# A change to a kernel

A Trainium2 kernel in raw Bass. Each change is traced through the code before it is run; then its result is given, and at the end why.

## The inputs

From the reference program:

~~~python
D_MODEL = 1024
BATCH = 1
SEQ = 512
DEPTH = 2
N_MIXERS = 2
N_MLSTM_LAYERS = (DEPTH + N_MIXERS - 1) // N_MIXERS
N_ATTN_LAYERS = DEPTH // N_MIXERS
MLSTM_HEADS = 4
MLSTM_QK_DIM = D_MODEL // (2 * MLSTM_HEADS)
MLSTM_V_DIM = D_MODEL // MLSTM_HEADS
MLSTM_CHUNK = 128
MLSTM_N_GATES = 4 * MLSTM_HEADS
MLSTM_IN_WIDTH = 2 * MLSTM_HEADS * MLSTM_QK_DIM + 2 * D_MODEL + MLSTM_N_GATES
FGATE_BIAS_LO = 3.0
FGATE_BIAS_HI = 6.0
ATTN_HEAD_DIM = 64
ATTN_Q_HEADS = D_MODEL // ATTN_HEAD_DIM
ATTN_KV_HEADS = 4
ATTN_GROUP = ATTN_Q_HEADS // ATTN_KV_HEADS
WINDOW = 128
ATTN_BLOCK = 128
ATTN_IN_WIDTH = (ATTN_Q_HEADS + 2 * ATTN_KV_HEADS) * ATTN_HEAD_DIM
ROPE_THETA = 10000.0
D_FF = -(-(8 * D_MODEL) // (3 * 256)) * 256
EPS = 1e-6
N_HEADS_A = 8
HEAD_DIM_A = 64
KV_LATENT = 256
IDX_HEADS = 8
IDX_DIM = 64
TOPK_MAX = 256
Q_BLOCK = 128
SSM_D_INNER = 1024
SSM_HEADS = 16
SSM_HEAD_DIM = SSM_D_INNER // SSM_HEADS
SSM_GROUPS = 2
SSM_STATE = 128
SSM_CONV = 4
SSM_CHUNK = 128
def setup_inputs(seed=0):
    out = dict(first_inputs(seed))
    for name, value in second_inputs(seed + 1).items():
        if name != "x":
            out[name + "_2"] = value
    return out
def setup_inputs(seed=0):
    import zlib
    import numpy as np
    out = dict(_drawn_inputs(seed))
    spreads = {}
    factors = {'attn_sink': 8.0,
     'l0_kv_norm_2': 8.0,
     'l0_ssm_norm_2': 2.859,
     'l0_ffn_norm_2': 3.407,
     'l1_conv_norm_2': 2.698,
     'l1_ffn_norm_2': 6.102,
     'final_norm_2': 2.826}
    for name, (base, spread) in spreads.items():
        noise = np.random.default_rng([zlib.crc32(name.encode()), seed]).standard_normal(out[name].shape)
        drawn = base * np.exp(spread * noise) if base else spread * noise
        out[name] = __import__('jax').numpy.asarray(drawn.astype(out[name].dtype))
    for name, factor in factors.items():
        out[name] = (out[name] * factor).astype(out[name].dtype)
    return out
~~~

## The kernel

This version passes the check below. Parts that the changes do not touch are left out, as marked.

~~~python
from contextlib import ExitStack
import numpy as np
import concourse.bass as bass
from concourse import mybir
F32 = mybir.dt.float32
F32R = mybir.dt.float32r
BF16 = mybir.dt.bfloat16
I32 = mybir.dt.int32
ALU = mybir.AluOpType
ACT = mybir.ActivationFunctionType
AX_X = mybir.AxisListType.X
ds = bass.ds
P = 128
S = 512
NT = S // P
D = 1024
KD = D // P
# ... lines 18 to 23 left out
AH, AKV, AHD, WINDOW = 16, 4, 64, 128
NHA, HDA, LAT, TOPK = 8, 64, 256, 128
SH, SHD, SN, SG = 16, 64, 128, 2
DOWN_KTS = ((0, 8), (8, 8), (16, 6))
def build(nc, A, out):
    def rows(w, kt0, nk, c0, n):
        return w[kt0 * P:(kt0 + nk) * P, c0:c0 + n].rearrange("(k p) n -> p k n", p=P)
    panels, groups = [], []
    first_panel, first_group = {}, {}
    def stage(name):
        first_panel[name], first_group[name] = len(panels), len(groups)
    def panel(w, c0, kts=((0, KD),), engine="act", parts=None):
        for kt0, nk in kts:
            pieces = parts or [(0, c0, PW)]
            panels.append((nk, [(dst, n, rows(w, kt0, nk, src, n)) for dst, src, n in pieces]))
# ... lines 39 to 75 left out
    for j in range(4):
        parts = []
        for t in (2 * j, 2 * j + 1):
            for half in range(2):
                head = 8 * (t // 4) + 4 * half + t % 4
                parts.append(((t % 2) * P + half * AHD, head * AHD, AHD))
# ... lines 82 to 87 left out
    panel(w, 0, engine="dve", parts=[(0, o_ik, HDA), (HDA, o_ik, HDA), (P, o_iw, NHA), (P + 32, o_dt, SH)])
# ... lines 89 to 93 left out
    stage("s_q")
# ... lines 95 to 99 left out
    stage("s_z")
# ... lines 101 to 117 left out
    group_panel, n = [], 0
    for k, _ in groups:
        group_panel.append(n)
# ... lines 121 to 136 left out
    emptied = {"act": 0, "dve": 0, "gate": 0}
    for g, (_, e) in enumerate(groups):
        if e in emptied:
            emptied[e] += 1
            drained_at[g] = (e, emptied[e])
    for name, norm in OUT_NORM.items():
        for c in range(D // PW):
            drained_at[first_group[name] + c] = ("stream", 4 * norm + c + 1)
    for j in range(6):
        drained_at[first_group["s_xbc"] + j] = ("conv", 2 * j + 2)
    for name in FFN:
        for j in range(NPAIR):
            drained_at[first_group[name + "_up"] + 2 * j + 1] = ("unit", unit_of[name] + j + 1)
    ctx = ExitStack()
    with ctx:
        def sem(name):
            return ctx.enter_context(nc.semaphore(name))
        base = (nc.sbuf_base + 63) // 64 * 64
        top = nc.sbuf_usable_end
        ctx.enter_context(nc.sbuf_tensor("slab", [P, (top - base) // 4 - 32], F32))
        cursor = [base]
        def put(name, shape, dt=F32):
            size = int(np.prod(shape[1:])) * (2 if dt == BF16 else 4)
            t = nc.alloc_sbuf_tensor_at(name, shape, dt, offset=cursor[0])
            cursor[0] = (cursor[0] + size + 63) // 64 * 64
            assert cursor[0] <= top, (name, cursor[0] - top)
            return t
        xT = put("xT", [P, KD, S])
        xn_at = cursor[0]
        xn_hi = put("xn_hi", [P, KD, S], F32R)
        xn_lo = put("xn_lo", [P, KD, S], F32R)
        w_raw = [put(f"w_raw{i}", [P, 8, PW]) for i in range(2)]
# ... lines 169 to 174 stand in the diff
        ones = put("ones", [P, P])
        cols = put("cols", [P, 98])
        cols2 = put("cols2", [P, 84])
        eps_col = put("eps_col", [P, 1])
        half_col = put("half_col", [P, 4])
        small = put("small", [P, 64])
        fin_r = small[:, 48:48 + NT]
        arena = cursor[0]
        a_hi = put("a_hi", [P, KF, S], F32R)
        a_lo = put("a_lo", [P, KF, S], F32R)
        cursor[0] = arena
        x_tok = put("x_tok", [P, NT, D])
        wrow = put("wrow", [98, P])
        wrow2 = put("wrow2", [84, P])
        cursor[0] = arena
        o_tok = put("o_tok", [P, NT, D])
        cursor[0] = xn_at
        fin_x = put("fin_x", [P, KD, S])
        cursor[0] = (top - 6 * 1024) // 64 * 64
        n4_w = put("n4_w", [P, 2, S])
        n4_sum = put("n4_sum", [P, S])
        cursor[0] = arena
        m_sw = [put(f"m_sw{i}", [P, 2, 1280]) for i in range(2)]
        m_qT = put("m_qT", [P, MH, S])
        m_kT = put("m_kT", [P, MH, S])
        m_v = put("m_v", [P, NT, MH, MDV + 1])
        m_oT = put("m_oT", [P, KD, S])
        m_row = put("m_row", [36, 5, S])
        m_sel = put("m_sel", [100, 2 * MH, P], F32R)
        m_col = put("m_col", [P, NT, 2, 36])
        m_hs = put("m_hs", [P, 2, NT, MDV])
        m_bg = put("m_bg", [36, 2])
        m_max = put("m_max", [100, S], F32R)
        m_pd = [put(f"m_pd{i}", [P, 640]) for i in range(2)]
        cursor[0] = arena
        w_q = put("w_q", [P, AH, S], F32R)
        w_khi = put("w_khi", [P, AKV, S], F32R)
        w_klo = put("w_klo", [P, AKV, S], F32R)
        w_v = put("w_v", [P, NT, AKV * AHD])
        w_o = put("w_o", [P, NT, AH * AHD])
        w_mask = put("w_mask", [P, 3 * P])
        w_sink = put("w_sink", [P, AH])
        w_rcol = put("w_rcol", [P, NT])
        w_st = put("w_st", [P, 96])
        w_t1 = put("w_t1", [P, 4, S])
        w_tail = cursor[0]
        w_raw2 = put("w_raw2", [P, 4, S])
        w_t2 = put("w_t2", [P, S])
        w_cos = put("w_cos", [P, S])
        w_sin = put("w_sin", [P, S])
        w_ang = put("w_ang", [P, S])
        w_int = put("w_int", [P, S], I32)
        w_perm = put("w_perm", [P, P])
        w_freq = put("w_freq", [P, 1])
        w_sign = put("w_sign", [P, 1])
        cursor[0] = w_tail
        w_sc = [put(f"w_sc{i}", [P, 4, 3 * P]) for i in range(2)]
        w_pt = [put(f"w_pt{i}", [P, 3, P]) for i in range(2)]
        cursor[0] = arena
        s_xbc = put("s_xbc", [P, 12, S])
        s_row = put("s_row", [48, 3, S])
        s_run = put("s_run", [48, 1280])
        s_col = put("s_col", [P, NT, 2, 48])
        s_iw = put("s_iw", [P, NT, 48])
# ... lines 239 to 244 stand in the diff
        s_mask = put("s_mask", [P, NT, S])
        s_tail = cursor[0]
        s_iq = put("s_iq", [P, NHA, S], F32R)
        s_ikhi = put("s_ikhi", [P, S], F32R)
        s_iklo = put("s_iklo", [P, S], F32R)
        s_relu = put("s_relu", [P, 2, S])
        cursor[0] = s_tail
        s_ckv = put("s_ckv", [P, 2, S])
        s_uk = put("s_uk", [P, 2, NHA * HDA])
        s_uv = put("s_uv", [P, 2, NHA * HDA])
        s_acc = put("s_acc", [P, 2, S])
        cursor[0] = s_tail
        s_z = put("s_z", [P, KD, S])
        s_sel = put("s_sel", [112, SH, P], F32R)
        s_sum = put("s_sum", [112, 1280], F32R)
        s_selc = put("s_selc", [P, SH])
        s_identb = put("s_identb", [P, P], BF16)
# ... lines 262 to 268 stand in the diff
        ya_lo = put("ya_lo", [P, 4, S], F32R)
        s_dec = [put(f"s_dec{i}", [P, 1280]) for i in range(2)]
        s_std = put("s_std", [P, 2, S])
        assert cursor[0] <= s_tail
        cursor[0] = xn_at
        s_xdt = put("s_xdt", [P, NT, D])
        s_cb = put("s_cb", [P, SG, 1280])
        cursor[0] = arena
        c_hi = put("c_hi", [P, KD, S], F32R)
        c_lo = put("c_lo", [P, KD, S], F32R)
        c_gate = put("c_gate", [P, 2, S])
        c_u = put("c_u", [P, 2, S])
        c_acc = put("c_acc", [P, 2, S])
        c_r2 = put("c_r2", [P, S])
        w_names = dict(sc=w_sc, pt=w_pt, v=w_v, o=w_o, st=w_st)
        bank = ctx.enter_context(nc.psum_tensor("bank", [P, 8, 512], F32))
        SUM = 7
        SCORE_BANKS = (0, 1, 6, 7)
        w_landed = [sem(f"w_landed{i}") for i in range(2)]
        hi_split = sem("hi_split")
        lo_split = sem("lo_split")
        w_used = sem("w_used")
        x_upd = sem("x_upd")
        sq_done = sem("sq_done")
        sq_added = sem("sq_added")
        sq_paired = sem("sq_paired")
        sq_summed = sem("sq_summed")
        sum_closed = sem("sum_closed")
        std_done = sem("std_done")
        t_ready = sem("t_ready")
        t_hi = sem("t_hi")
        t_lo = sem("t_lo")
        drained = {"act": sem("drained_act"), "dve": sem("drained_dve"), "stream": x_upd, "unit": t_ready,
                   "gate": sem("gate_scaled")}
        silu_done = sem("silu_done")
        up_read = sem("up_read")
        bg_in = sem("bg_in")
        dve_chain = sem("dve_chain")
        act_chain = sem("act_chain")
# ... lines 308 to 339 left out
        m_hsum = sem("m_hsum")
        m_ss = sem("m_ss")
        m_ms = sem("m_ms")
        m_rs = sem("m_rs")
        m_hn = sem("m_hn")
        m_rel = sem("m_rel")
        m_turn = sem("m_turn")
        w_par = sem("w_par")
        w_consts = sem("w_consts")
        w_ready = sem("w_ready")
        w_arg = sem("w_arg")
        w_trig = sem("w_trig")
        w_rawd = sem("w_rawd")
        w_rot = sem("w_rot")
        w_rope = sem("w_rope")
        w_factor = sem("w_factor")
        w_fturned = sem("w_fturned")
        w_qkhi = sem("w_qkhi")
        w_qklo = sem("w_qklo")
        def attention_sems(x):
            return {n: sem(f"{x}_{n}") for n in ("scores", "masked", "negmax", "expd", "esink", "turned", "pt_dve",
                                                 "pt_act", "pv", "out")}
        w_sem = attention_sems("w")
        w_quads = []
        for c, g in [(c, 2 * half + i) for half in range(2) for c in range(NT) for i in range(2)]:
                k0, k1 = max(c - 1, 0) * P, min(c + 2, NT) * P
                w_quads.append(dict(c=c, k0=k0, n=k1 - k0, mask=w_mask[:, k0 - (c - 1) * P:k1 - (c - 1) * P],
                                    o=4 * g * AHD, sink=w_sink[:, 4 * g:4 * g + 4],
                                    v=[g * AHD] * 4,
                                    qk=[[(w_q[:, 4 * g + i, c * P:(c + 1) * P], k[:, g, k0:k1]) for k in (w_khi, w_klo)]
                                        for i in range(4)]))
        s_sem = attention_sems("s")
# ... lines 372 to 384 stand in the diff
        c_sems = {n: sem("c_" + n) for n in ("u", "acc", "first")}
        g_end = first_group["f3_down"] + 3
        fin_bank = [4, 5, 6, 2 * ((g_end + 1) % 2), 2 * ((g_end + 1) % 2) + 1, 2 * (g_end % 2), 2 * (g_end % 2) + 1, 4]
        def weight(n, k):
            i = 8 * (n + (n > 4)) + k
            return cols[:, i:i + 1]
        AT_ONCE = (0,)
        def spaced(n):
            return n - sum(1 for a in AT_ONCE if a < n)
        def q_head(r, t, half):
            tile = 2 * (r - 1) + t
            return 8 * (tile // 4) + 4 * half + tile % 4
        chained = {"dve": 0, "act": 0, "pool": 0}
        chain_sem = {"dve": dve_chain, "act": act_chain, "pool": pool_chain}
        def link(eng, who, ins):
            chained[who] += 1
            ins.then_inc(chain_sem[who], 1)
            eng.wait_ge(chain_sem[who], chained[who])
        NPAR = 16 * 16
        block = ctx.enter_context(nc.Block())
        @block.sync
        def _(sp):
            sp.dma_start(x_tok[:], A["x"].rearrange("b (t p) d -> p (b t) d", p=P)).then_inc(x_in, 16)
            def load(n):
                if n >= 2:
                    sp.wait_ge(lo_split, n - 1)
                nk, pieces = panels[n]
                for dst, cnt, src in pieces:
                    sp.dma_start(w_raw[n % 2][:, 0:nk, dst:dst + cnt], src).then_inc(w_landed[n % 2], 16)
            def load_ffn(name):
                wg, wu, wd, _ = FFN[name]
                n = first_panel[name + "_up"]
# ... lines 417 to 445 left out
        def _(pe):
# ... lines 447 to 452 left out
            def products(n, nk, kt0, rhs, g, first=True, last=True, unit=None):
                pe.wait_ge(lo_split, n + 1)
                hi, lo, b = w_hi[n % 2], w_lo[n % 2], 2 * (g % 2)
                for k in range(nk):
# ... lines 457 to 459 left out
                    for t in range(2):
                        o, c = bank[:, b + t, :], slice(t * P, (t + 1) * P)
# ... lines 462 to 464 left out
                mm.then_inc(w_used, 1)
            def products_by_token(n, g):
                pe.wait_ge(lo_split, n + 1)
                hi, lo, b = w_hi[n % 2], w_lo[n % 2], 2 * (g % 2)
                for rt in range(NT):
                    o, c = bank[:, b + rt // 2, (rt % 2) * PW:(rt % 2 + 1) * PW], slice(rt * P, (rt + 1) * P)
# ... lines 471 to 474 left out
                mm.then_inc(w_used, 1)
            def project(name, count, unit=None, by_token=False):
                for i in range(count):
                    g = first_group[name] + i
                    wait_pair(g)
                    if by_token:
                        products_by_token(group_panel[g], g)
                    else:
                        products(group_panel[g], KD, 0, xn, g, unit=unit if i == 0 else None)
# ... lines 484 to 497 left out
            def out_proj(name, norm, rhs, unit, kts=((0, KD),)):
                for c in range(D // PW):
                    g = first_group[name] + c
                    wait_pair(g)
                    for i, (kt0, nk) in enumerate(kts):
                        products(group_panel[g] + i, nk, kt0, rhs, g, i == 0, i == len(kts) - 1,
                                 unit=unit if c == 0 else None)
            def ffn(name):
# ... lines 506 to 510 left out
                def half(j, i, first=False):
# ... lines 512 to 519 left out
                    for k in range(KD):
                        if i == 0:
                            pe.wait_ge(t_lo, unit_of[f"n{norm}"] + k + 1)
                        for t in range(2):
                            o, c = bank[:, b + t, :], slice(t * P, (t + 1) * P)
# ... lines 525 to 527 left out
                    mm.then_inc(w_used, 1)
                half(0, 0, first=True)
                norm_sum(norm)
                half(0, 1)
                with pe.Fori(1, NPAIR) as j:
                    half(j, 0)
                    half(j, 1)
# ... lines 535 to 537 left out
                with pe.Fori(0, 2) as c:
                    for i in range(6):
# ... lines 540 to 550 left out
                        for k in range(nk):
                            xh, xl = a_hi[:, kt0 + k, :], a_lo[:, kt0 + k, :]
                            for t in range(2):
                                o, cc = bank[:, b + t, :], slice(t * P, (t + 1) * P)
# ... lines 555 to 557 left out
                        mm.then_inc(w_used, 1)
# ... lines 559 to 634 left out
            def attention(quads, m, q, before=None):
                NQ = len(quads)
                def scores(Q):
# ... lines 638 to 640 left out
                    for i in range(4):
# ... lines 642 to 644 left out
                        for a, b in u["qk"][i]:
                            mm = pe.matmul(bank[:, SCORE_BANKS[i], 0:u["n"]], a, b, start=b is u["qk"][i][0][1],
                                           stop=b is u["qk"][i][-1][1])
# ... lines 648 to 688 left out
            def window_attention():
# ... lines 690 to 707 left out
                for j in range(4):
                    g = first_group["a_q"] + j
                    wait_pair(g)
                    products(group_panel[g], KD, 0, xn, g)
# ... lines 712 to 728 left out
            def sparse_and_scan():
# ... lines 730 to 737 left out
                pe.wait_ge(q["rows"], 5)
                pe.wait_ge(q["iwc"], 1)
                for t in range(NT):
                    pe.transpose(bank[:, 6, (2 * t) * 48:(2 * t + 1) * 48], s_row[:, 1, t * P:(t + 1) * P], ident[0:48, 0:48])
                    mm = pe.transpose(bank[:, 6, (2 * t + 1) * 48:(2 * t + 2) * 48], s_run[:, OFF[t]:OFF[t] + P],
                                      ident[0:48, 0:48])
                mm.then_inc(q["colt"], 1)
                pe.wait_ge(drained["dve"], drained_at[first_group["s_iq"] + 1][1])
                for i, (c, h) in enumerate(INDEX):
                    if i >= 2:
                        pe.wait_ge(q["relu"], i - 1)
                    n = (c + 1) * P
                    a = s_iq[:, h, c * P:(c + 1) * P]
                    pe.matmul(bank[:, 4 + i % 2, 0:n], a, s_ikhi[:, 0:n], start=True, stop=False)
                    pe.matmul(bank[:, 4 + i % 2, 0:n], a, s_iklo[:, 0:n], start=False, stop=True).then_inc(q["il"], 1)
                pe.wait_ge(q["cold"], 2)
                pe.wait_ge(q["sq"], 1)
                for t in range(2):
                    mm = pe.matmul(bank[:, 6, :], ones[:], sq[:, t, :], start=t == 0, stop=t == 1)
                mm.then_inc(q["sum"], 1)
                project("s_q", 2)
                pe.wait_ge(q["relu"], len(INDEX))
                pe.wait_ge(q["par"], 16 * 6)
                pe.wait_ge(q["norm"], 2)
                for i in range(8):
                    if i >= 2:
                        pe.wait_ge(q["kvd"], i - 1)
                    for kk in range(2):
                        a, b = (s_uk[:, kk, i * P:(i + 1) * P], s_ckv[:, kk, :]) if i < 4 else \
                               (s_ckv[:, kk, (i - 4) * P:(i - 3) * P], s_uv[:, kk, :])
                        mm = pe.matmul(bank[:, 4 + i % 2, :], a, b, start=kk == 0, stop=kk == 1)
                    mm.then_inc(q["kv"], 1)
                project("s_xbc", 6)
                project("s_z", 4)
                g = first_group["s_out"]
                wait_pair(g)
# ... lines 774 to 780 stand in the diff
                for k in range(KD):
                    if k >= 2:
                        pe.wait_ge(q["xd"], k - 1)
                    for t in range(NT):
                        mm = pe.transpose(bank[:, k % 2, t * P:(t + 1) * P], s_xbc[:, k, t * P:(t + 1) * P], ident[:])
                    mm.then_inc(q["xt"], 1)
                    gr, j = k // NT, k % NT
                    if k >= 2:
                        pe.wait_ge(q["cbc"], k - 1)
                    pe.matmul(bank[:, 2 + k % 2, 0:S - j * P], s_xbc[:, KD + gr, j * P:(j + 1) * P],
                              s_xbc[:, KD + SG + gr, j * P:S], start=True, stop=True).then_inc(q["cbm"], 1)
                pe.wait_ge(q["cbc"], SG * NT)
                pe.wait_ge(q["xd"], KD)
                pe.wait_ge(q["sel"], SH + 3)
                def spread(h):
                    for i, parts in enumerate((((0, 0),), ((1, 0), (3, 384)), ((2, 0),))):
                        x = 3 * h + i
                        if x >= 4:
                            pe.wait_ge(q["dec"], x - 3)
                        for j, o in parts:
                            n = S - j * P
                            pe.matmul(bank[:, x % 4, o:o + n], s_sel[:, h, :], s_sum[:, OFF[j]:OFF[j] + n],
                                      start=True, stop=False)
                            mm = pe.matmul(bank[:, x % 4, o:o + P], s_identb[:], s_trib[:], start=False, stop=True)
                        mm.then_inc(q["bc"], 1)
                def head(h):
                    t, pb = h // 2, 64 * (h % 2)
                    if h % 2 == 0 and t >= 2:
                        pe.wait_ge(q["yd"], t - 1)
                    pe.wait_ge(q["g"], h + 1)
                    for j in range(NT):
                        mm = pe.matmul(bank[pb:pb + 64, 4 + t % 2, j * P:S], s_xdt[:, j, h * SHD:(h + 1) * SHD],
                                       s_dec[h % 2][:, OFF[j]:OFF[j] + S - j * P], start=j == 0, stop=j == NT - 1)
                    mm.then_inc(q["y"], 1)
                def sum_y(t):
                    pe.wait_ge(q["ysq"], t + 1)
                    pe.matmul(bank[:, 7 if t < 4 else 6, :], ones[:], sq[:, t % 2, :], start=t % 4 == 0, stop=t % 4 == 3)\
                      .then_inc(q["ysum"], 1)
# ... lines 819 to 826 left out
                pe.wait_ge(q["yroot"], 2)
                out_proj("s_out", 6, lambda k: (ya_hi[:, k, :], ya_lo[:, k, :]) if k < 4 else xn(k - 4),
                         unit_of["s_a"], kts=((0, 6), (6, 6)))
            def short_conv():
                for j in range(12):
                    g = first_group["c_in"] + j
                    wait_pair(g)
                    products(group_panel[g], KD, 0, xn, g, unit=unit_of["n6"] if j == 0 else None)
# ... lines 835 to 880 left out
        def _(act):
            def split_hi(n):
                act.wait_ge(w_landed[n % 2], landed_at[n])
                if n >= 2:
                    act.wait_ge(w_used, n - 1)
                nk = panels[n][0]
                act.activation(w_hi[n % 2][:, 0:nk, :], w_raw[n % 2][:, 0:nk, :], ACT.Copy).then_inc(hi_split, 1)
# ... lines 888 to 890 left out
            def wait_group(g):
                act.wait_ge(w_used, group_panel[g] + groups[g][0])
            def pair(g):
                return bank[:, 2 * (g % 2):2 * (g % 2) + 2, :]
            def unit_hi(u, dst):
                act.wait_ge(t_ready, u + 1)
                act.activation(dst, tmp[:, u % 2, :], ACT.Copy).then_inc(t_hi, 1)
# ... lines 898 to 916 left out
            def weighted_units(n, last, beside=False):
                if not beside:
                    act.wait_ge(w_used, last + 1)
# ... lines 920 to 924 left out
            def ffn(name):
# ... lines 926 to 928 left out
                def pairs(j, first=False):
                    act.wait_ge(w_landed[n % 2], j * 16 + (landed_at[n] + 16))
                    act.wait_ge(w_used, j * 2 + (n + 1))
                    act.activation(w_hi[n % 2][:], w_raw[n % 2][:], ACT.Copy).then_inc(hi_split, 1)
# ... lines 933 to 937 left out
                    act.activation(a_hi[:, ds(j * 2, 2), :], tmp[:], ACT.Copy).then_inc(t_hi, 1)
                    act.wait_ge(w_landed[(n + 1) % 2], j * 16 + (landed_at[n + 1] + 16))
                    act.wait_ge(w_used, j * 2 + (n + 2))
                    act.activation(w_hi[(n + 1) % 2][:], w_raw[(n + 1) % 2][:], ACT.Copy).then_inc(hi_split, 1)
# ... lines 942 to 960 left out
            def mlstm():
                norm(0)
                split_hi(1)
                for j in range(2):
                    g = first_group["m_q"] + j
                    wait_group(g)
                    act.activation(m_qT[:, 2 * j:2 * j + 2, :], pair(g), ACT.Copy, scale=float(MDK) ** -0.5)\
                       .then_inc(drained["act"], 1)
                    next_hi(group_panel[g])
                g = first_group["m_g"]
                wait_group(g)
                for d in range(2):
                    r = slice(32 * d, 32 * d + MH)
                    link(act, "act", act.activation(m_row[r, 0, :], bank[r, 2 * (g % 2) + 1, :], ACT.Abs, bias=m_bg[r, 1:2]))
                act.nop().then_inc(m_abs, 1)
                for d in range(2):
                    r = slice(32 * d, 32 * d + MH)
                    link(act, "act", act.activation(m_row[r, 0, :], m_row[r, 0, :], ACT.Exp, scale=-1.0))
                for d in range(2):
                    r = slice(32 * d, 32 * d + MH)
                    act.activation(m_row[r, 0, :], m_row[r, 0, :], ACT.Ln, bias=1.0).then_inc(m_soft, 1)
                next_hi(group_panel[g])
                for j in range(2):
                    g = first_group["m_k"] + j
                    wait_group(g)
                    act.activation(m_kT[:, 2 * j:2 * j + 2, :], pair(g), ACT.Copy).then_inc(drained["act"], 1)
                    next_hi(group_panel[g])
                for j in range(4):
                    next_hi(group_panel[first_group["m_v"] + j])
                for j in range(4):
# ... lines 991 to 993 left out
                    next_hi(group_panel[g])
# ... lines 995 to 1034 left out
            def attention(quads, m, q):
# ... lines 1036 to 1047 left out
                def copy(e):
# ... lines 1049 to 1053 left out
                    act.activation(m["pt"][e % 2][:, 0:nb, :], bank[:, 2 + e % 2, 0:u["n"]].rearrange("p (j t) -> p j t", t=P),
                                   ACT.Copy).then_inc(q["pt_act"], 1)
# ... lines 1056 to 1065 left out
            def turn_out(unit, count, hi):
                for k in range(count):
                    act.wait_ge(t_ready, unit + k + 1)
                    act.activation(hi[:, k, :], bank[:, k % 2, :], ACT.Copy).then_inc(t_hi, 1)
            def window_attention():
                act.wait_ge(w_used, first_panel["a_k"])
# ... lines 1072 to 1074 left out
                def turned_hi(r):
                    for t in range(2):
                        slot = 2 * (r % 2) + t
                        act.wait_ge(w_rope, 2 * r + t + 1)
                        for half in range(2):
                            rows = slice(64 * half, 64 * half + 64)
                            if r == 0:
                                for out_rows in (slice(0, 64), slice(64, 128)):
                                    last = act.activation(w_khi[out_rows, 2 * t + half, :], w_t1[rows, slot, :], ACT.Copy)
                            else:
                                last = act.activation(w_q[rows, q_head(r, t, half), :], w_t1[rows, slot, :], ACT.Copy)
                        last.then_inc(w_qkhi, 1)
                def raw_pair(g, r):
# ... lines 1088 to 1090 left out
                    for t in range(2):
                        ins = act.activation(w_raw2[:, 2 * (r % 2) + t, :], bank[:, 2 * (g % 2) + t, :], ACT.Copy)
# ... lines 1093 to 1097 left out
                    next_hi(group_panel[g])
# ... lines 1099 to 1114 left out
            def sparse_and_scan():
# ... lines 1116 to 1127 left out
                r = slice(32, 48)
# ... lines 1129 to 1133 left out
                for j in range(2):
                    g = first_group["s_iq"] + j
                    wait_group(g)
                    for half in range(2):
                        rows = slice(64 * half, 64 * half + 64)
                        last = act.activation(s_iq[rows, 4 * j + half:4 * j + 4:2, :], pair(g)[rows], ACT.Copy)
                    last.then_inc(q["iq"], 1)
                    next_hi(group_panel[g])
# ... lines 1142 to 1149 left out
                for kk in range(2):
                    act.dma_start(s_uv[:, kk, :].rearrange("p (h d) -> p h d", h=NHA),
# ... lines 1152 to 1154 left out
                act.activation(sq[:], pair(g), ACT.Square).then_inc(q["sq"], 1)
                act.activation(s_ckv[:], pair(g), ACT.Copy).then_inc(drained["act"], 1)
                next_hi(group_panel[g])
                act.wait_ge(q["sum"], 1)
                act.activation(rstd[:], bank[:, 6, :], ACT.Sqrt, bias=eps_col[:, 0:1], scale=1.0 / LAT).then_inc(q["std"], 1)
                for j in range(2):
                    g = first_group["s_q"] + j
                    wait_group(g)
                    act.activation(s_qT[:, 2 * j:2 * j + 2, :], pair(g), ACT.Copy).then_inc(drained["act"], 1)
                    act.wait_ge(drained["act"], drained_at[g][1])
                    act.nop().then_inc(q["q"], 1)
                    next_hi(group_panel[g])
                for i in range(8):
                    act.wait_ge(q["kv"], i + 1)
                    dst = s_kT[:, i, :] if i < 4 else s_v[:, i - 4, :]
                    act.activation(dst, bank[:, 4 + i % 2, :], ACT.Copy).then_inc(q["kvd"], 1)
                act.wait_ge(q["score"], len(INDEX))
                for j in range(6):
                    g = first_group["s_xbc"] + j
                    wait_group(g)
                    if j >= 1:
                        act.wait_ge(q["silu"], 2 * j)
                    for t in range(2):
                        k = 2 * j + t
                        act.activation(s_acc[:, t, :], pair(g)[:, t, :], ACT.Identity, scale=cols2[:, 36 + k:37 + k],
                                       bias=cols2[:, 48 + k:49 + k]).then_inc(q["tap"], 1)
                    next_hi(group_panel[g])
                    for t in range(2):
                        k = 2 * j + t
                        act.wait_ge(q["conv"], k + 1)
                        act.activation(s_xbc[:, k, :], s_acc[:, t, :], ACT.Silu).then_inc(q["silu"], 1)
                for j in range(4):
                    g = first_group["s_z"] + j
# ... lines 1188 to 1193 stand in the diff
                    gr, j = i // NT, i % NT
                    act.wait_ge(q["cbm"], i + 1)
                    act.activation(s_cb[:, gr, OFF[j]:OFF[j] + S - j * P], bank[:, 2 + i % 2, 0:S - j * P], ACT.Copy)\
                       .then_inc(q["cbc"], 1)
                def decays(h):
                    if h >= 2:
                        act.wait_ge(q["y"], h - 1)
                    for i, parts in enumerate((((0, 0),), ((1, 0), (3, 384)), ((2, 0),))):
                        x = 3 * h + i
                        act.wait_ge(q["bc"], x + 1)
                        for j, o in parts:
                            n = S - j * P
                            last = act.activation(s_dec[h % 2][:, OFF[j]:OFF[j] + n], bank[:, x % 4, o:o + n], ACT.Exp,
                                                  bias=s_col[:, j, 1, 32 + h:33 + h])
                        last.then_inc(q["dec"], 1)
                def square_y(t):
                    act.wait_ge(q["gz"], t + 1)
                    if t >= 2:
                        act.wait_ge(q["ysum"], t - 1)
                    act.activation(sq[:, t % 2, :], s_xbc[:, t, :], ACT.Square).then_inc(q["ysq"], 1)
                decays(0)
                for h in range(SH):
                    if h + 1 < SH:
                        decays(h + 1)
                    if h % 2 and h >= 3:
                        square_y(h // 2 - 1)
                square_y(KD - 1)
                act.wait_ge(q["ysum"], KD)
                for gr in range(SG):
                    act.activation(s_std[:, gr, :], bank[:, 7 - gr, :], ACT.Sqrt, bias=eps_col[:, 0:1],
                                   scale=1.0 / (SHD * SH // SG)).then_inc(q["yroot"], 1)
                for k in range(KD):
# ... lines 1226 to 1232 left out
            def short_conv():
                for j in range(4):
# ... lines 1235 to 1238 left out
                    act.activation(c_gate[:], pair(g), ACT.Copy).then_inc(drained["act"], 1)
                    next_hi(group_panel[g])
                    if j == 0:
                        root(6)
                    next_hi(group_panel[g] + 1)
                    for t in range(2):
                        unit_hi(unit_of["c_h"] + 2 * j + t, c_hi[:, 2 * j + t, :])
                    next_hi(group_panel[g] + 2)
# ... lines 1247 to 1280 left out
        def _(dve):
# ... lines 1282 to 1289 left out
            def wait_group(g):
                dve.wait_ge(w_used, group_panel[g] + groups[g][0])
# ... lines 1292 to 1334 left out
            def ffn(name):
# ... lines 1336 to 1339 left out
                def pairs(j, first=False):
# ... lines 1341 to 1346 left out
                    dve.wait_ge(w_used, j * 2 + (n + 1))
                    dve.tensor_tensor(sq[:], pair(g), factor, ALU.mult).then_inc(drained["gate"], 1)
                    dve.wait_ge(w_used, j * 2 + (n + 2))
# ... lines 1350 to 1377 left out
            def mlstm():
# ... lines 1379 to 1395 left out
                rr = [slice(32 * d, 32 * d + MH) for d in range(2)]
# ... lines 1397 to 1402 left out
                link(dve, "dve", dve.engine_nop())
                dve.engine_nop().then_inc(drained["dve"], 1)
# ... lines 1405 to 1407 left out
                next_lo(group_panel[g])
# ... lines 1409 to 1425 left out
                for j in range(4):
# ... lines 1427 to 1430 left out
                    next_lo(group_panel[g])
# ... lines 1432 to 1450 left out
                def numerator(h, i):
# ... lines 1452 to 1468 left out
                    dve.engine_nop().then_inc(m_rel, 1)
# ... lines 1470 to 1480 left out
                def turn(h):
# ... lines 1482 to 1491 left out
                    dve.engine_nop().then_inc(m_rel, 1)
# ... lines 1493 to 1575 left out
            def window_attention():
# ... lines 1577 to 1624 left out
                def turned_lo(r):
                    for t in range(2):
                        slot = 2 * (r % 2) + t
                        dve.wait_ge(w_qkhi, 2 * r + t + 1)
                        for half in range(2):
                            rows, across = slice(64 * half, 64 * half + 64), slice(64 - 64 * half, 128 - 64 * half)
                            if r == 0:
                                kv = 2 * t + half
                                for out_rows in (rows, across):
                                    last = dve.tensor_tensor(w_klo[out_rows, kv, :], w_t1[rows, slot, :],
                                                             w_khi[rows, kv, :].bitcast(F32), ALU.subtract)
                            else:
                                head = q_head(r, t, half)
                                last = dve.tensor_tensor(w_q[across, head, :], w_t1[rows, slot, :],
                                                         w_q[rows, head, :].bitcast(F32), ALU.subtract)
# ... lines 1640 to 1678 left out
            def sparse_and_scan():
                q = s_sems
                def iq_lo(j):
                    g = first_group["s_iq"] + j
                    dve.wait_ge(q["iq"], j + 1)
                    for half in range(2):
                        rows, across = slice(64 * half, 64 * half + 64), slice(64 - 64 * half, 128 - 64 * half)
                        heads = slice(4 * j + half, 4 * j + 4, 2)
                        last = dve.tensor_tensor(s_iq[across, heads, :], pair(g)[rows], s_iq[rows, heads, :].bitcast(F32),
# ... lines 1688 to 1697 left out
                dve.engine_nop().then_inc(q["row"], 1)
                next_lo(group_panel[g])
# ... lines 1700 to 1702 left out
                r = slice(32, 48)
# ... lines 1704 to 1707 left out
                dve.tensor_tensor(s_row[r, 1, :], s_row[r, 1, :], s_row[r, 2, :], ALU.add).then_inc(q["rows"], 1)
                dve.wait_ge(q["rows"], 1)
                link(dve, "dve", dve.tensor_scalar(s_row[r, 2, :], s_row[r, 1, :], s_par[r, 2:3], -1.0, ALU.mult, ALU.mult))
                for j in range(NT):
                    n = S - j * P
                    dve.tensor_tensor_scan(s_run[r, OFF[j]:OFF[j] + n], ones[r, 0:1].to_broadcast([16, n]), s_row[r, 2, j * P:S],
                                           0.0, ALU.mult, ALU.add).then_inc(q["rows"], 1)
# ... lines 1715 to 1717 left out
                dve.tensor_scalar(s_iw[:], bank[:, 6, 0:NT * 48].rearrange("p (t c) -> p t c", t=NT),
                                  float(NHA) ** -0.5 * float(HDA) ** -0.5, None, ALU.mult).then_inc(q["iwc"], 1)
# ... lines 1720 to 1746 left out
                dve.engine_nop().then_inc(q["picked"], 1)
# ... lines 1748 to 1761 left out
                for j in range(2):
                    some_picks(6)
                    next_lo(first_panel["s_q"] + j)
                some_picks(6)
                for j in range(6):
# ... lines 1767 to 1781 left out
                    next_lo(group_panel[g])
                    some_picks(3)
                dve.wait_ge(q["silu"], 12)
                dve.tensor_copy(s_identb[:], ident[:]).then_inc(q["sel"], 1)
                link(dve, "dve", dve.tensor_tensor(s_selc[:], ident[:, 32:32 + SH], ident[:, 96:96 + SH], ALU.add))
                for h in range(SH):
                    dve.tensor_scalar(s_sel[:, h, :], ones[0:112, :], s_selc[0:112, h:h + 1], None, ALU.mult)\
                       .then_inc(q["sel"], 1)
                dve.wait_ge(q["sumz"], 1)
                dve.wait_ge(q["rows"], 5)
                link(dve, "dve", dve.tensor_copy(s_sum[32:48, :], s_run[32:48, :]))
                dve.tensor_tensor(s_sum[96:112, :], s_run[32:48, :], s_sum[32:48, :].bitcast(F32), ALU.subtract)\
                   .then_inc(q["sel"], 1)
                for j in range(4):
                    next_lo(first_panel["s_z"] + j)
# ... lines 1797 to 1799 left out
                wait_group(first_group["s_z"] + 3)
                attention(s_quads, s_names, s_sem)
                turn_out(unit_of["s_a"], 4, ya_hi, ya_lo)
                for k in range(KD):
                    dve.wait_ge(q["xt"], k + 1)
                    dve.tensor_tensor(s_xdt[:, :, k * P:(k + 1) * P].rearrange("p t (h n) -> p t h n", h=2),
                                      bank[:, k % 2, :].rearrange("p (t h n) -> p t h n", t=NT, h=2),
                                      s_col[:, :, 0, 32 + 2 * k:34 + 2 * k].unsqueeze(3).to_broadcast([P, NT, 2, SHD]),
                                      ALU.mult).then_inc(q["xd"], 1)
                def decayed(h):
                    gr = h // (SH // SG)
                    dve.wait_ge(q["dec"], 3 * h + 3)
                    if h == 0:
                        dve.wait_ge(q["cbc"], SG * NT)
                    dve.tensor_tensor(s_dec[h % 2][:], s_dec[h % 2][:], s_cb[:, gr, :], ALU.mult).then_inc(q["g"], 1)
                def gate(t):
                    dve.wait_ge(q["y"], 2 * t + 2)
                    dve.scalar_tensor_tensor(out=s_xbc[:, t, :], in0=s_xbc[:, t, :], scalar=s_par[:, 8 + t:9 + t],
                                             in1=bank[:, 4 + t % 2, :], op0=ALU.mult, op1=ALU.add).then_inc(q["yd"], 1)
                    dve.wait_ge(q["yd"], t + 1)
                    dve.tensor_tensor(s_xbc[:, t, :], s_xbc[:, t, :], s_z[:, t, :], ALU.mult).then_inc(q["gz"], 1)
# ... lines 1821 to 1826 left out
                dve.wait_ge(q["yroot"], 2)
                link(dve, "dve", dve.reciprocal(s_std[:], s_std[:]))
                dve.wait_ge(q["gz"], KD)
                u = unit_of["s_y"]
                for k in range(KD + 1):
                    if k < KD:
                        dve.wait_ge(t_lo, u + k - 1)
                        dve.scalar_tensor_tensor(out=tmp[:, (u + k) % 2, :], in0=s_xbc[:, k, :],
                                                 scalar=cols[:, 88 + k:89 + k], in1=s_std[:, k // 4, :],
# ... lines 1836 to 1844 left out
            def short_conv():
                for j in range(4):
                    g = first_group["c_in"] + 3 * j
                    next_lo(group_panel[g])
# ... lines 1849 to 1859 left out
                    next_lo(group_panel[g] + 1)
# ... lines 1861 to 1883 left out
                    next_lo(group_panel[g] + 2)
# ... lines 1885 to 1920 left out
        def _(pool):
# ... lines 1922 to 1955 left out
                        link(pool, "pool", pool.tensor_tensor(rstd[:], rstd[:], sq[:, 0, :], ALU.add))
                        pool.tensor_tensor(rstd[:], rstd[:], sq[:, 1, :], ALU.add).then_inc(sq_added, 1)
                    if double:
                        pool.wait_ge(n4_sq, c + 1)
                        if c == 0:
                            pool.tensor_tensor(n4_sum[:], n4_w[:, 0, :], n4_w[:, 1, :], ALU.add).then_inc(n4_added, 1)
                        else:
                            pool.wait_ge(n4_added, c)
                            link(pool, "pool", pool.tensor_tensor(n4_sum[:], n4_sum[:], n4_w[:, 0, :], ALU.add))
                            pool.tensor_tensor(n4_sum[:], n4_sum[:], n4_w[:, 1, :], ALU.add).then_inc(n4_added, 1)
            mlstm()
            add_squares(1)
            add_squares(2)
            pool.wait_ge(sum_closed, 3)
            link(pool, "pool", pool.memset(w_mask[:], 0.0))
            w = w_mask[:, 0:P]
            pool.affine_select(out=w, in_=w, compare_op=ALU.is_ge, fill=-BIG, base=0,
                               pattern=[[1, P]], channel_multiplier=-1)
            w = w_mask[:, 2 * P:3 * P]
            pool.affine_select(out=w, in_=w, compare_op=ALU.is_ge, fill=-BIG, base=0,
                               pattern=[[-1, P]], channel_multiplier=1).then_inc(w_consts, 1)
            add_squares(3)
            add_squares(4, double=True)
            q = s_sems
            pool.wait_ge(n4_scaled, 1)
            pool.memset(s_run[:], 0.0)
            pool.memset(s_mask[:, 0, 0:P], 0.0)
            link(pool, "pool", pool.memset(s_row[:], 0.0))
            pool.engine_nop().then_inc(q["zero"], 1)
            for c in range(NT):
                if c:
                    pool.wait_ge(q["score"], NHA * c)
# ... lines 1988 to 1998 stand in the diff
        "mlstm_norm_w", "mlstm_w_out", "attn_w_in", "attn_sink", "attn_w_out", "ffn_w_in", "ffn_w_out",
        "l0_attn_norm_2", "l0_in_w_2", "l0_kv_norm_2", "l0_w_uk_2", "l0_w_uv_2", "l0_conv_w_2", "l0_conv_b_2",
        "l0_dt_bias_2", "l0_A_log_2", "l0_D_2", "l0_ssm_norm_2", "l0_out_w_2", "l0_ffn_norm_2",
        "l0_w_gate_2", "l0_w_up_2", "l0_w_down_2", "l1_conv_norm_2", "l1_in_w_2", "l1_conv_w_2",
        "l1_out_w_2", "l1_ffn_norm_2", "l1_w_gate_2", "l1_w_up_2", "l1_w_down_2", "final_norm_2"]
def layout(inputs):
    arrays = {name: np.ascontiguousarray(inputs[name]) for name in _INS}
    arrays["l0_w_uk_2"] = np.ascontiguousarray(arrays["l0_w_uk_2"].transpose(2, 0, 1))
    arrays["l0_D_cols"] = np.ascontiguousarray(np.repeat(arrays.pop("l0_D_2").reshape(KD, 2).T, SHD, axis=0))
    half = AHD // 2
    freq = np.float32(10000.0) ** (-np.arange(half, dtype=np.float32) / np.float32(half))
    arrays["inv_freq"] = np.tile(freq.astype(np.float32), P // half).reshape(P, 1)
    return arrays
def kernel(**inputs):
    import concourse.bacc as _bacc
    from concourse.bass_utils import run_bass_kernel_spmd as _run
    nc = _bacc.Bacc("TRN2", target_bir_lowering=False, num_devices=1)
    arrays, args = {}, {}
    for name, a in layout(inputs).items():
        arrays[f"in_{name}_dram"] = a
        args[name] = nc.dram_tensor(f"in_{name}_dram", a.shape, mybir.dt.from_np(a.dtype), kind="ExternalInput").ap()
    out = nc.dram_tensor("out_0_dram", (1, S, D), F32, kind="ExternalOutput").ap()
    build(nc, args, out)
    r = _run(nc, [arrays], core_ids=[0])
    return r.results[0]["out_0_dram"]
~~~

## The check

Each version is built for the chip and then run in the instruction-level simulator with its race detector on. The run must end, and the outputs must be finite and agree with the reference within bounds. A version can fail by a data race, a semaphore race, a deadlock, NaN or inf, wrong values, a read of memory that it has not written, or a refusal by the build. The simulator fills memory that was never written with NaN and refuses most reads of bytes that still belong to an earlier tile. The race detector takes semaphore waits and drains, with what follows from them, as order. Queue order serves between TensorE's matmuls and transposes, except in the row-tile case below; on another engine it does not order a compute instruction's write after an earlier compute instruction's read, whatever the distance. It also counts as data races, when nothing orders them, two engines on one PSUM bank and 32-partition quadrant, reads included; two matmuls from different row tiles of one tiling mode into one bank and quadrant; and two Pool instructions in which different Q7 cores both read or both write the same 16 partitions, the cores being counted from each operand's start partition. A wait on an engine's compute instruction covers its earlier compute instructions. Most reads of SBUF or PSUM bytes last written under another tensor's name are refused, padding included.

## Change 1, to the kernel above

~~~diff
--- before.py
+++ after.py
@@ -169,6 +169,7 @@
         w_hi = [put(f"w_hi{i}", [P, 8, PW], F32R) for i in range(2)]
         w_lo = [put(f"w_lo{i}", [P, 8, PW], F32R) for i in range(2)]
         sq = put("sq", [P, 2, S])
+        tmp_at = cursor[0]
         tmp = put("tmp", [P, 2, S])
         rstd = put("rstd", [P, S])
         ident = put("ident", [P, P])
@@ -239,6 +240,7 @@
         s_par = put("s_par", [P, 16])
         s_st = put("s_st", [P, 96])
         s_m8 = put("s_m8", [P, 8])
+        q_at = cursor[0]
         s_qT = put("s_qT", [P, NHA // 2, S])
         s_kT = put("s_kT", [P, NHA // 2, S])
         s_v = put("s_v", [P, NT, NHA * HDA])
@@ -262,7 +264,11 @@
         s_trib = put("s_trib", [P, P], BF16)
         cursor[0] = xn_at
         s_sc = [put(f"s_sc{i}", [P, 4, S]) for i in range(2)]
+        s_q = put("s_q", [P, NHA, S])
+        assert cursor[0] <= xn_at + 32 * 1024
+        cursor[0] = tmp_at
         s_pt = [put(f"s_pt{i}", [P, NT, P]) for i in range(2)]
+        cursor[0] = q_at
         s_o = put("s_o", [P, NT, NHA * HDA])
         cursor[0] = s_tail - 32 * 1024
         ya_hi = put("ya_hi", [P, 4, S], F32R)
@@ -372,13 +378,13 @@
         s_names = dict(sc=s_sc, pt=s_pt, v=s_v, o=s_o, st=s_st)
         s_quads = [dict(c=c, k0=0, n=(c + 1) * P, mask=s_mask[:, c, 0:(c + 1) * P], o=q * 256,
                         v=[(4 * q + i) * HDA for i in range(4)],
-                        qk=[[(s_qT[64 * (i % 2):64 * (i % 2) + 64, 2 * q + i // 2, c * P:(c + 1) * P],
-                              s_kT[64 * (i % 2):64 * (i % 2) + 64, 2 * q + i // 2, 0:(c + 1) * P])] for i in range(4)])
+                        qk=[[(s_q[:, 4 * q + i, c * P:(c + 1) * P], s_kT[:, 2 * q + i // 2, 0:(c + 1) * P])]
+                            for i in range(4)])
                    for c in range(NT) for q in range(2)]
         s_sems = {n: sem("s_" + n) for n in (
             "par", "zero", "sq", "sum", "std", "raw", "norm", "ik", "iq", "q", "kv", "kvd", "row", "iwt", "iwc", "il",
             "relu", "score", "causal", "picked", "soft", "bexp", "rows", "colt", "cold", "tap", "conv", "silu", "xt",
-            "xd", "sumz", "cbm", "cbc", "sel", "bc", "dec", "tri", "g", "y", "yd", "gz", "ysq", "ysum", "yroot", "z")}
+            "xd", "sumz", "qz", "cbm", "cbc", "sel", "bc", "dec", "tri", "g", "y", "yd", "gz", "ysq", "ysum", "yroot", "z")}
         drained["conv"] = s_sems["conv"]
         OFF = [0, 512, 896, 1152]
         INDEX = [(c, h) for c in range(1, NT) for h in range(NHA)]
@@ -774,7 +780,8 @@
                 wait_pair(g + 1)
                 pe.wait_ge(q["std"], 1)
                 pe.wait_ge(q["kvd"], 8)
-                pe.wait_ge(q["q"], 2)
+                pe.wait_ge(q["qz"], 2)
+                pe.wait_ge(q["q"], 4)
                 attention(s_quads, s_names, s_sem)
                 turn_out(s_o, unit_of["s_a"], 4, s_sem["out"], len(s_quads))
                 pe.wait_ge(q["silu"], 12)
@@ -1188,6 +1195,9 @@
                     wait_group(g)
                     act.activation(s_z[:, 2 * j:2 * j + 2, :], pair(g), ACT.Silu).then_inc(drained["act"], 1)
                     next_hi(group_panel[g])
+                for half in range(2):
+                    rows = slice(64 * half, 64 * half + 64)
+                    act.activation(s_q[rows, half::2, :], s_qT[rows], ACT.Copy).then_inc(q["q"], 1)
                 attention(s_quads, s_names, s_sem)
                 turn_out(unit_of["s_a"], 4, ya_hi)
                 for i in range(SG * NT):
@@ -1988,11 +1998,16 @@
                 w = s_mask[:, c, c * P:(c + 1) * P]
                 pool.affine_select(out=w, in_=w, compare_op=ALU.is_ge, fill=-BIG, base=0,
                                    pattern=[[-1, P]], channel_multiplier=1).then_inc(q["causal"], 1)
+            last_z = first_group["s_z"] + 3
             pool.wait_ge(q["silu"], 12)
             pool.memset(s_sum[:].bitcast(F32), 0.0).then_inc(q["sumz"], 1)
             link(pool, "pool", pool.memset(s_trib[:], 0.0))
             pool.affine_select(out=s_trib[:], in_=s_trib[:], compare_op=ALU.is_ge, fill=-1.0e30, base=0,
                                pattern=[[1, P]], channel_multiplier=-1).then_inc(q["sel"], 1)
+            pool.wait_ge(w_used, group_panel[last_z] + 1)
+            for half in range(2):
+                link(pool, "pool", pool.engine_nop())
+                pool.memset(s_q[64 - 64 * half:128 - 64 * half, half::2, :], 0.0).then_inc(q["qz"], 1)
             for n in (5, 6, 7, 8):
                 add_squares(n)
 _INS = ["x", "positions", "norm_mix_w", "norm_ffn_w", "norm_final_w", "mlstm_w_in", "mlstm_b_gate",
~~~

### Trace

1. Hunks, in order.
 - `tmp_at` marks the byte where `tmp` starts.
 - `q_at` marks the byte where `s_qT` starts.
 - New `s_q` [P,8,S] F32 after `s_sc` at `xn_at`, with an assert. `s_pt` moves to `tmp_at`, `s_o` to `q_at`.
 - Score operands in `s_quads` become full-height `s_q` heads against full-height `s_kT`.
 - New semaphore `qz`.
 - PE waits `qz >= 2` and `q >= 4` before attention.
 - ACT copies `s_qT` halves into `s_q`, with two increments of `q`.
 - Pool zeroes the other halves of `s_q`, with two increments of `qz`.

2. Sizes per partition. `xn_hi` and `xn_lo` are 8*512*4 = 16384 bytes each. The two `s_sc` take 2*8192 = 16384 and `s_q` takes 16384, so the cursor ends at `xn_at` + 32768. The assert holds with equality, and `s_q` occupies exactly `xn_lo`. `s_pt` is 2*4*128*4 = 4096 bytes and `tmp` is 2*512*4 = 4096, so `rstd` is untouched. `s_o` is 4*512*4 = 8192, the size of `s_qT`, so `s_kT` is untouched.

3. Does the zero-padded product equal the old one? Head 4q+i with i even has its values in rows 0..63 of block 2q+i//2. ACT with half=0 writes `s_q[0:64, 0::2, :]` from `s_qT[0:64]`, so head 2m receives block m. With half=1, rows 64..127 go to the odd heads. Pool with half=0 zeroes rows 64..127 of the even heads, and with half=1 rows 0..63 of the odd heads. The four pieces tile `s_q`. The other head's key rows are multiplied by finite zeros. The product closes as equal.

4. Is `s_q` ready for its first read? `q` receives 2 increments in the `s_q` projection loop and 2 from the copies: 4 in all, so `pe.wait_ge(q["q"], 4)` needs both copies. `qz` reaches 2 with both memsets. The source `s_qT` was written by ACT, which then waited `act.wait_ge(drained["act"], drained_at[g][1])`. This closes.

5. Can the new writes hit `xn_lo` while PE reads it? The ACT copies follow `wait_group` for j = 3 of `s_z`. Pool waits `w_used >= group_panel[last_z] + 1`, the same count for a one-panel group. All projections that read `xn` are then complete. Pool and ACT touch disjoint pieces of `s_q`. This closes.

6. Could Pool's wait hang? The increments `sumz` and the Pool `sel`, which DVE and PE need, are issued before it. PE's `s_z` products need split weights and drained pairs, and neither depends on `qz`. The `add_squares(5)` work belongs to the later norm. No cycle appears. The `link` on `engine_nop` increments and waits its own chain count.

7. After attention, `s_cb` (10240 bytes at `xn_at` + 16384) overwrites `s_q`. ACT writes it after `act.wait_ge(q["cbm"], i + 1)`, a PE matmul issued after all scores. That closes, since a wait covers the earlier instructions of that engine. `s_xdt` covers `s_sc` only.

8. `s_pt` on `tmp`: the earlier norm's users of `tmp` fed `xn`, whose reads are finished. The printed later writer is the `s_y` loop, behind `yroot` and hence behind PE's work after attention. The bodies of DVE's convolution and of attention's DVE part are left out, so an unseen user of `tmp` is not judged.

9. First write of `s_o` against the last read of `s_qT`: output follows PE's value product, PE had waited for `q >= 4`, and ACT had then read both halves. This closes.

10. What else lies on `q_at`? The printed order after it is `s_qT` 8192, `s_kT` 8192, `s_v` 8192, `s_mask` 4*512*4 = 8192, then `s_tail = cursor[0]`. So `s_tail - q_at` = 32768. The next allocation is `cursor[0] = s_tail - 32 * 1024` and `ya_hi = put("ya_hi", [P, 4, S], F32R)`. Therefore `ya_hi` starts at `q_at` and occupies exactly the 8192 bytes of the new `s_o`. Before the change it lay over `s_qT`, dead by then, while `s_o` lay in the `xn` region.

11. Are `s_o` and `ya_hi` live together? PE calls `turn_out(s_o, unit_of["s_a"], 4, ...)` and ACT `turn_out(unit_of["s_a"], 4, ya_hi)`. ACT's body is printed: wait `t_ready >= unit + k + 1`, then `act.activation(hi[:, k, :], bank[:, k % 2, :], ACT.Copy)`. PE's body is left out, but four units of 128 features come from `s_o` [P, 4 token tiles, 512 features], so unit k needs columns k*128..k*128+127 of every token tile.
 - k = 0: PE turns columns 0..127 and signals. ACT writes `ya_hi[:, 0, :]`, bytes 0..2047, which are all 512 features of `s_o[:, 0, :]`.
 - k = 1: PE reads `s_o[:, 0, 128:256]`, bytes 512..1023, into bank 1. ACT's k = 0 write has waited only for unit 0, and bank 1 gives PE no reason to wait for that write. Read and write overlap unordered.
 - k = 2: bank 0 is reused, so PE must come after ACT's k = 0 read of it. It then reads `s_o[:, 0, 256:384]`, already replaced under the name `ya_hi`.
 - k = 3: the same with columns 384..511.

12. Could a left-out wait rescue this? ACT's printed wait for k = 0 asks only for unit 0's signal, and four units share two banks through `bank[:, k % 2, :]`. Not all transposes can precede the first ACT copy. If PE waited for ACT before k = 1, the read would be of overwritten bytes instead. No arrangement keeps `s_o` whole.

13. `ya_lo` starts at `q_at` + 8192, over `s_kT`, whose scores are finished. `s_dec` and `s_std` lie over `s_v` and `s_mask`, dead after attention. Only `ya_hi` clashes.

14. Ranking. The earliest conflict is ACT's write of `ya_hi[:, 0, :]` against PE's unit 1 transposes of `s_o`, with no semaphore between them. The read of replaced bytes at unit 2 comes later, after that write, and wrong values would come after both. The build has no reason to object. The forecast is a data race in the turning of `s_o`.

Verdict before the run: it fails with a data race (chance of passing: 3 in 100).

### Result

The version failed with a data race.

~~~text
RaceCondition: Single-core race (core 0)
WRITE(ya_hi_146) without proper synchronization with prior op READ(s_o_145) which is PE instruction #6438, but this WRITE is only synchronized with PE instructions through #6437.
Prior Instruction I-5668 :  PE Matmult out=[dt.float32@bank_set+512:[[4096, 128], [1, 128]]] in=[dt.float32@ident_61_set:[[128, 128], [1, 128]], dt.float32@s_o_145_set+128:[[2048, 128], [1, 128]]] start_tensor_calc=True stop_tensor_calc=True is_transpose=True tile_size=(128, 128) tile_position=(0, 0) 
Current Instruction I-9466 : ACT Activation wait:S[t_ready]>=79 out=[dt.float32r@ya_hi_146_set:[[2048, 128], [1, 512]]] in=[dt.float32@bank_set:[[4096, 128], [1, 512]], 0, 1, 0] func=ActivationFunctionType.Copy  update:S[t_hi]++1
~~~

## Trying a fix

Step 11 found this fault: ACT's I-9466, behind `t_ready` >= 79, writes `ya_hi` while PE instruction #6438 (I-5668) reads `s_o`+128, the unit 1 columns; the wait reaches #6437 only. The repair tried gives both tensors separate bytes; reordering the later scan buffers does so.

~~~diff
--- before.py
+++ after.py
@@ -272,8 +272,8 @@
         s_o = put("s_o", [P, NT, NHA * HDA])
         cursor[0] = s_tail - 32 * 1024
+        s_dec = [put(f"s_dec{i}", [P, 1280]) for i in range(2)]
+        s_std = put("s_std", [P, 2, S])
         ya_hi = put("ya_hi", [P, 4, S], F32R)
         ya_lo = put("ya_lo", [P, 4, S], F32R)
-        s_dec = [put(f"s_dec{i}", [P, 1280]) for i in range(2)]
-        s_std = put("s_std", [P, 2, S])
         assert cursor[0] <= s_tail
         cursor[0] = xn_at
~~~

The two `s_dec` and `s_std` take 14336 bytes from `q_at`, so `ya_hi` starts beyond the 8192 of `s_o`; the total stays 30720. `s_dec` waits for `bc`, behind PE's last turn. `ya_lo` now overlaps `s_mask`, whose reads precede the scores' exponentials, values and turns. The remaining risk is a hidden use of `tmp` under `s_pt` or another fault the first race hid; that is moderate to small. Chance of passing: 86 in 100.

The patched version passed the check.

The pass confirms that `ya_hi` and `ya_lo`, now at `q_at` + 14336 and + 22528, fit over tensors that are dead when the turn starts, and that `s_dec` may lie on `s_o`; the patched version was not run on a chip. The patch cures the fault by giving the two live tensors separate bytes. It adds no wait and gives up no part of the change. The try's order of the `s_mask` reads and of PE's last turn rests partly on the bodies of `attention` and `turn_out`, which are left out; for these the pass is the evidence.

## Why change 1 failed

The rule is the check's: a write needs a path of semaphore waits or drains from the earlier read of the same bytes on another engine. Before the change no such path was needed here, since `s_o` sat in the `xn_at` region, away from `ya_hi`.

A chip would be harmed too: the Trainium skill's architecture overview says that engines run in parallel and are ordered only through semaphores, and unit 2 would read replaced data. Not run there.

The trace in hindsight. The forecast was right. Steps 10 and 11 decided it and hold: the two markers name one address, and ACT's k = 0 write meets PE's unit 1 read. Steps 11 and 12 worked around PE's left-out `turn_out` body; the message confirms the operand's column offset and the bank. Step 8 left unseen users of `tmp` open; the patched version keeps `s_pt` there, which settles it for the check only. The second fault that the trace named, replaced bytes read at unit 2, is absent from the patched version, because nothing written during the turn lies on `s_o` any more.

To carry over. When a buffer is moved to a region named by one marker, compute its address against later allocations placed from another marker (here `s_tail - 32 * 1024`), and check whether any tensor placed there, a consumer's output included, is written while the buffer is still to be read.
